# A change to a kernel

A Trainium2 kernel in raw Bass. Each change is traced through the code before it is run; then its result is given, and at the end why.

## The inputs

From the reference program:

~~~python
D_MODEL = 1024
BATCH = 1
SEQ = 512
DEPTH = 2
GRID_W = 64
CTX_LEN = 256
N_EVEN = (DEPTH + 1) // 2
N_ODD = DEPTH // 2
EPS = 1e-6
ML_HEADS = 4
ML_DK = 64
ML_DV = 128
ML_CHUNK = 64
SC_WIDTH = D_MODEL // 2
CONV_K = 3
HYB_SIZES = (ML_HEADS * ML_DK, ML_HEADS * ML_DK, ML_HEADS * ML_DV, ML_HEADS * ML_DV, 4 * ML_HEADS, SC_WIDTH, SC_WIDTH, SC_WIDTH)
HYB_IN = sum(HYB_SIZES)
HYB_OUT = ML_HEADS * ML_DV + SC_WIDTH
ATT_HEADS = 16
KV_HEADS = 4
HEAD_DIM = 64
ATT_IN = (ATT_HEADS + 2 * KV_HEADS) * HEAD_DIM
Q_BLOCK = 128
ROPE_THETA = 10000.0
MLP_HIDDEN = 4 * D_MODEL
MEM_LEN = 256
ROPE_THETA_2 = 500000.0
MLA_HEADS = 8
MLA_NOPE = 64
MLA_ROPE = 32
MLA_V = 64
MLA_Q_LORA = 384
MLA_KV_LORA = 256
DIFF_HEADS = 8
DIFF_D = 64
DIFF_ROT = DIFF_D // 4
MEM_HEADS = 4
MEM_HD = 128
N_BRANCH = 3
D_FF = 4 * D_MODEL
DEEPNORM_ALPHA = (2 * DEPTH) ** 0.25
DEEPNORM_BETA = (8 * DEPTH) ** -0.25
LN_EPS = 1e-5
MLA_OUT = MLA_HEADS * MLA_V
DIFF_QK = DIFF_HEADS * 2 * DIFF_D
def setup_inputs(seed=0):
    out = dict(first_inputs(seed))
    for name, value in second_inputs(seed + 1).items():
        if name != "x":
            out[name + "_2"] = value
    return out
def setup_inputs(seed=0):
    import zlib
    import numpy as np
    out = dict(_drawn_inputs(seed))
    spreads = {}
    factors = {'mlstm_norm_g': 5.931,
     'q_norm_g': 8.0,
     'k_norm_g': 8.0,
     'b_gate_2': 8.0,
     'mla_q_norm_2': 8.0,
     'mla_kv_norm_2': 8.0,
     'mla_w_uq_2': 3.527,
     'diff_lambda_2': 5.394,
     'diff_subln_2': 8.0}
    for name, (base, spread) in spreads.items():
        noise = np.random.default_rng([zlib.crc32(name.encode()), seed]).standard_normal(out[name].shape)
        drawn = base * np.exp(spread * noise) if base else spread * noise
        out[name] = __import__('jax').numpy.asarray(drawn.astype(out[name].dtype))
    for name, factor in factors.items():
        out[name] = (out[name] * factor).astype(out[name].dtype)
    return out
~~~

## The kernel

This version passes the check below. Parts that the changes do not touch are left out, as marked.

~~~python
from contextlib import ExitStack, contextmanager
import concourse.bass as bass
from concourse import mybir
F32, F32R, I32 = mybir.dt.float32, mybir.dt.float32r, mybir.dt.int32
ACT, ALU, AXX = mybir.ActivationFunctionType, mybir.AluOpType, mybir.AxisListType.X
P = 128
D, KT = 1024, 8
CTX, SEQ = 256, 512
TOK = CTX + SEQ
HALF = TOK // 2
X0 = CTX
# ... lines 12 to 19 stand in the diff
PARTS = ((0, CTX, 1), (X0, SEQ, 0))
class Count:
    def __init__(self, credit=0):
        self.base, self.k = credit, 0
# ... lines 24 to 29 stand in the diff
        self.at, self.count, self.uses = 0, Count(), [Count() for _ in range(4)]
    def take(self, pe):
        b = self.at % 4
        self.at += 1
        pe.wait_ge(self.free[b], self.uses[b].next())
        return b
    def look(self, eng):
        b = self.at % 4
        self.at += 1
        eng.wait_ge(self.done, self.count.next())
        return b
    def skip(self, n=1):
        self.at += n
        self.count.next(n)
@contextmanager
def repeat(eng, trips, tiles, n_tiles, counts=(), chain=None):
    shape = ((1, n_tiles),) if isinstance(n_tiles, int) else n_tiles
    if tiles.free is None:
        pairs = [(tiles.count, sum(t * n for t, n in shape))]
    else:
        pairs = [(tiles.uses[b], sum(t * ((n - b + 3) // 4) for t, n in shape)) for b in range(4)]
    pairs += list(counts)
    if chain:
        pairs.append((chain[1], chain[2]))
    starts = [(c.base, c.k) for c, _ in pairs]
    tiles.at = 0
    eng.sem_inc(tiles.entered, 1)
    with eng.Fori(0, trips) as i:
        for (c, s), (b, k) in zip(pairs, starts):
            c.base, c.k = b + k + i * s, 0
        yield i
        if chain:
            eng.wait_ge(chain[0], chain[1].base + chain[1].k)
            assert chain[1].k < chain[2], chain[1].k
            eng.sem_inc(chain[0], chain[2] - chain[1].k)
            chain[1].k = chain[2]
        for c, s in pairs:
            assert c.k == s, (c.k, s, [x is c for x, _ in pairs].index(True), len(pairs))
    tiles.at = 0
    for (c, s), (b, k) in zip(pairs, starts):
        c.base, c.k = b, k + trips * s
def build(nc, a, out, n_blocks, extra):
    with ExitStack() as ctx:
        def sb(name, shape, dt=F32):
            return ctx.enter_context(nc.sbuf_tensor(name, shape, dt))
        def sem(name):
            return ctx.enter_context(nc.semaphore(name))
        psum = ctx.enter_context(nc.psum_tensor("psum", [P, 8, 512], F32))
        X = sb("X", [P, KT, TOK])
        Hh, Hl = sb("Hh", [P, KT, TOK], F32R), sb("Hl", [P, KT, TOK], F32R)
        Gh, Gl = sb("Gh", [P, KT, TOK], F32R), sb("Gl", [P, KT, TOK], F32R)
        raw = sb("raw", [P, 2, WORDS])
        Wh, Wl = sb("Wh", [P, 2, WORDS], F32R), sb("Wl", [P, 2, WORDS], F32R)
        M = sb("M", [P, 4096])
        hand = sb("hand", [P, 2, 512])
        Ph, Pl = sb("Ph", [P, 2, 512], F32R), sb("Pl", [P, 2, 512], F32R)
        Qh, Ql = sb("Qh", [P, 512], F32R), sb("Ql", [P, 512], F32R)
        Kh, Kl = sb("Kh", [P, TOK], F32R), sb("Kl", [P, TOK], F32R)
        Vh, Vl = sb("Vh", [P, 6, P], F32R), sb("Vl", [P, 6, P], F32R)
        diag = sb("diag", [P, 4, P], F32R)
        S0, S1 = sb("S0", [P, 512]), sb("S1", [P, 512])
# ... lines 91 to 102 stand in the diff
        arow = M[:, 3328:4096]
        w_landed = [sem("w_landed0"), sem("w_landed1")]
        w_high, w_low = sem("w_high"), sem("w_low")
        tile_done = sem("tile_done")
        bank_free = [sem(f"bank_free{b}") for b in range(4)]
        acc_done, acc_free = sem("acc_done"), sem("acc_free")
        handed, hand_free = sem("handed"), sem("hand_free")
        v_chain, a_chain = sem("v_chain"), sem("a_chain")
        for_pe, for_act = sem("for_pe"), sem("for_act")
# ... lines 112 to 149 stand in the diff
        @block.gpsimd
        def _(pool):
            pool.sem_inc(w_low, 2)
            with pool.Fori(0, n_blocks // 2) as i:
                for s in range(2):
# ... lines 155 to 161 stand in the diff
                            ("qg", 1), ("kg", 1), ("inv", 2), ("sign", 2))),
                     (LVEC, (("b_gate", 24), ("mla_q", 3), ("mla_kv", 2), ("subln", 1), ("ln1_g", 8), ("ln1_b", 8),
                             ("ln2_g", 8), ("ln2_b", 8), ("lam", 4), ("lam0", 1), ("lam1", 1)))):
    at = 0
    for name, width in items:
# ... lines 167 to 169 left out
NVEC, NLVEC = VEC[None], LVEC[None]
# ... lines 171 to 189 left out
def act_program(nc, block, v, n_blocks, extra):
    X, M, hand, raw, Wh, psum, vec, lvec, sc, tab = (v[n] for n in ("X", "M", "hand", "raw", "Wh", "psum", "vec", "lvec", "sc", "tab"))
    S0, S1, D32 = v["S0"], v["S1"], v["D32"]
    handed, hand_free, a_chain, for_act = v["handed"], v["hand_free"], v["a_chain"], v["for_act"]
    @block.scalar
    def _(act):
        tiles = Tiles(v["tile_done"], v["loops_entered"])
        blocks, landed = [0], [Count(), Count()]
        slots, given, wants, own = [0], Count(), Count(), Count()
        p_slot, pv = [0], Count()
        def next_weights():
            s = blocks[0] % 2
            blocks[0] += 1
            act.wait_ge(v["w_landed"][s], landed[s].next(16))
            act.activation(Wh[:, s], raw[:, s], ACT.Copy).then_inc(v["w_high"], 1)
        def give(src, func, n, p=slice(0, P), pieces=None, **kw):
            s = slots[0] % 2
            slots[0] += 1
            act.wait_ge(hand_free, given.next())
# ... lines 209 to 213 left out
        def from_bank(b, n, func, p=slice(0, P), **kw):
            give(psum[p, b, 0:n], func, n, p, **kw)
        def loop(trips, n_tiles, n_blocks, n_hand, n_wants, n_pv=0):
            assert n_blocks % 2 == 0 and (n_hand + n_pv) % 2 == 0
            counts = [(landed[0], 8 * n_blocks), (landed[1], 8 * n_blocks), (given, n_hand), (wants, n_wants), (pv, n_pv)]
            return repeat(act, trips, tiles, n_tiles, counts)
        def used(n=1):
            for _ in range(n):
# ... lines 222 to 234 stand in the diff
            shift = 0 if which == 0 else 3
            for i, (t0, n, k) in enumerate((t0, n, k) for t0, n in segs for k in range(KT)):
                act.wait_ge(for_act, wants.next())
                for lo, hi, c in parts_of(t0, n):
                    last = act.activation(v["Hh"][:, k, lo:hi], tab[:, i % 2 * SEQ + lo - t0:i % 2 * SEQ + hi - t0],
                                          ACT.Identity, bias=v["mod"][:, 6 * layer + shift, k, c:c + 1])
                last.then_inc(handed, 1)
        def shifted_layer_norm(bcol, to_h):
            for k in range(KT):
                act.wait_ge(for_act, wants.next())
                T, bias = M[:, k * SEQ:(k + 1) * SEQ], v["lvec"][:, bcol + k:bcol + k + 1]
                if to_h:
                    act.activation(v["Hh"][:, k, X0:TOK], T, ACT.Identity, bias=bias)
                act.activation(X[:, k, X0:TOK], T, ACT.Identity, bias=bias).then_inc(handed, 1)
# ... lines 249 to 258 left out
        def attend(nk, keys_per, scale, ahead=None):
# ... lines 260 to 262 left out
            for kt in range(nk):
                b = tiles.look(act)
                act.wait_ge(v["acc_done"], pv.next())
# ... lines 266 to 269 left out
                act.activation(hand[:, s], psum[:, b, :], ACT.Exp, scale=scale).then_inc(handed, 1)
# ... lines 271 to 274 left out
            last.then_inc(handed, 1)
        def last_weights():
            if extra:
                act.wait_ge(v["w_low"], n_blocks - extra + 1)
                next_weights()
# ... lines 280 to 289 stand in the diff
            act.wait_ge(for_act, wants.next())
            act.activation(tab[0:4, 0:TOK], tab[0:4, 0:TOK], ACT.Exp, scale=-1.0).then_inc(a_chain, 1)
            act.wait_ge(a_chain, own.next())
            give(tab[0:4, 0:512], ACT.Ln, 512, slice(0, 4), bias=sc[0:4, 62:63])
            give(tab[0:4, 512:TOK], ACT.Ln, TOK - 512, slice(0, 4), bias=sc[0:4, 62:63])
# ... lines 295 to 303 stand in the diff
                    act.wait_ge(for_act, wants.next())
                    for d in dirs:
                        lo, hi, dg = ml_range(group, kt, d)
                        S, j = (S0, 0) if d == "f" else (S1, 1)
                        bias = dict(bias=v["acol"][:, j, kt, h:h + 1])
# ... lines 309 to 316 left out
                    tiles.skip(1)
                    pv.next(len(dirs))
                act.wait_ge(for_act, wants.next())
                for j in range(2):
                    give(psum[:, 6 + j, 0:n], ACT.Abs, n)
# ... lines 322 to 333 stand in the diff
        shifted_rms(ALL_SEGS, 0, 1)
        mlp(ALL_SEGS)
        norm(ALL_SEGS)
        shifted_rms(ALL_SEGS, 1, 0)
        act.wait_ge(for_act, wants.next())
        act.dma_start(M[:, 0:1024], v["a"]["axial"]).then_inc(v["layer_loaded"], 16)
# ... lines 340 to 358 left out
        act.wait_ge(for_act, wants.next())
        act.dma_start(M[:, 0:512].bitcast(I32), v["a"]["pos"]).then_inc(v["layer_loaded"], 16)
        for j in range(2):
            for t in (2 * j + 1, 2 * j):
                act.wait_ge(for_act, wants.next())
                act.activation(tab[:, t * 512:(t + 1) * 512], S0[:], ACT.Sin).then_inc(v["sines"], 1)
        act.wait_ge(for_act, wants.next())
# ... lines 366 to 374 left out
def second_act(act, v, tiles, used, give, from_bank, loop, norm, mlp, attend, sums, shifted_layer_norm, wants):
    lvec, sc, psum = v["lvec"], v["sc"], v["psum"]
# ... lines 377 to 386 left out
    for _ in range(6):
# ... lines 388 to 390 left out
        from_bank(tiles.look(act), SEQ, ACT.Sqrt, scale=1.0 / n, bias=sc[:, 60:61])
    with loop(4, 24, 2, 0, 0, 8):
        for _ in range(2):
# ... lines 394 to 399 left out
        from_bank(tiles.look(act), SEQ, ACT.Sqrt, scale=1.0 / 128, bias=sc[:, 61:62])
    def diff_head(first=False, last=False):
        def ahead(c):
# ... lines 403 to 406 left out
            if c == 0 and not first:
                act.wait_ge(v["for_act"], wants.next())
# ... lines 409 to 417 left out
        for _ in range(2):
# ... lines 419 to 423 left out
        for _ in range(2):
# ... lines 425 to 431 left out
    norm(X_SEGS, mean=True)
    shifted_layer_norm(LVEC["ln1_b"], True)
    mlp(X_SEGS)
    norm(X_SEGS, mean=True)
    shifted_layer_norm(LVEC["ln2_b"], False)
def pe_program(nc, block, v, n_blocks):
    Hh, Hl, Gh, Gl, Wh, Wl = (v[n] for n in ("Hh", "Hl", "Gh", "Gl", "Wh", "Wl"))
    Ph, Pl, Qh, Ql, Kh, Kl, Vh, Vl = (v[n] for n in ("Ph", "Pl", "Qh", "Ql", "Kh", "Kl", "Vh", "Vl"))
    psum, S0, S1, M, tab, diag, onesr = (v[n] for n in ("psum", "S0", "S1", "M", "tab", "diag", "onesr"))
    ones, bones, ident, rot0, rot1, rot2 = (v[n] for n in ("ones", "bones", "ident", "rot0", "rot1", "rot2"))
    @block.tensor
    def _(pe):
        tiles = Tiles(v["tile_done"], v["loops_entered"], v["bank_free"])
        n_block, low, ready, acc = [0], Count(2), Count(), Count()
        p_slot = [0]
        def weights(width=P):
            s = n_block[0] % 2
            n_block[0] += 1
            pe.wait_ge(v["w_low"], low.next())
            return tuple(w[:, s].rearrange("p (k m) -> p k m", m=width) for w in (Wh, Wl))
        def loop(trips, n_tiles, n_blocks, n_ready, n_acc=0):
            return repeat(pe, trips, tiles, n_tiles, [(low, n_blocks), (ready, n_ready), (acc, n_acc)])
        def wait_ready(n=1):
            pe.wait_ge(v["for_pe"], ready.next(n))
# ... lines 456 to 459 left out
        def project(w, cols, act, t0, n, per_k=None, ks=range(KT), m=P):
            b = tiles.take(pe)
            for k in ks:
                if per_k:
                    wait_ready(per_k)
                mm = mm3(psum[0:m, b, 0:n], (w[0][:, k, cols], w[1][:, k, cols]),
                         (act[0][:, k, t0:t0 + n], act[1][:, k, t0:t0 + n]), k == ks[0], k == ks[-1])
            mm.then_inc(v["tile_done"], 1)
        def project_tokens(w, cols, act_tile, token_tiles, ks=range(KT)):
            b = tiles.take(pe)
            n = cols.stop - cols.start
            for i, tt in enumerate(token_tiles):
                for k in ks:
                    mm = mm3(psum[:, b, i * n:(i + 1) * n], (act_tile(0, k, tt), act_tile(1, k, tt)),
                             (w[0][:, k, cols], w[1][:, k, cols]), k == ks[0], k == ks[-1])
            mm.then_inc(v["tile_done"], 1)
        def exact(dst_rows, n, lhsT, rhs):
            b = tiles.take(pe)
            pe.matmul(psum[0:dst_rows, b, 0:n], lhsT, rhs, start=True, stop=True).then_inc(v["tile_done"], 1)
        H, G = (Hh, Hl), (Gh, Gl)
        def stats(segs, mean=False):
# ... lines 481 to 497 left out
        def attend(rows, nk, keys_per, accs, wait_acc=True, ahead=None):
            width = nk * P // keys_per
            for qb in range(4):
                for c in range(keys_per):
                    b = tiles.take(pe)
                    pe.matmul(psum[:, b, 0:width], Qh[rows, qb * P:(qb + 1) * P], Kh[rows, c * width:(c + 1) * width],
                              start=True, stop=True).then_inc(v["tile_done"], 1)
# ... lines 505 to 507 left out
            def scores(kt):
# ... lines 509 to 511 left out
                pe.matmul(psum[:, b, :], onesr[:], diag[:].rearrange("p b q -> p (b q)"), start=False,
                          stop=True).then_inc(v["tile_done"], 1)
            for kt in range(min(2, nk)):
                scores(kt)
            for kt in range(nk):
# ... lines 517 to 519 left out
                if kt == 0 and wait_acc:
                    pe.wait_ge(v["acc_free"], acc.next())
# ... lines 522 to 525 left out
                mm = mm3(psum[:, accs[0], :], val, (Ph[:, s], Pl[:, s]), first, last)
                if len(accs) == 2:
                    pe.matmul(psum[:, accs[1], :], onesr[:], Ph[:, s], start=first, stop=False)
                    mm = pe.matmul(psum[:, accs[1], :], onesr[:], Pl[:, s], start=False, stop=last)
                mm.then_inc(v["acc_done"], 1)
        def h_tokens(part, k, tt):
# ... lines 532 to 553 stand in the diff
            project(w, slice(0, P), H, t0, n, per_k=1)
        for d in range(2):
            wait_ready()
            b = tiles.take(pe)
            for tt in range(6):
# ... lines 559 to 571 stand in the diff
                for d in range(2):
                    exact(P, n, v["selh"][0:4, :], M[0:4, d * TOK + g0:d * TOK + g0 + n])
                pend = []
                started = set()
                steps = ML_KEYS[group]
                total = sum(len(dirs) for _, dirs in steps)
                pe.wait_ge(v["acc_free"], acc.next())
                def values(kt, d, count):
# ... lines 580 to 583 left out
                    lo, hi, _ = ml_range(group, kt, d)
# ... lines 585 to 590 left out
                for kt, dirs in steps + ((None, ""),):
                    if kt is not None:
                        b = tiles.take(pe)
                        keys = slice(kt * P, (kt + 1) * P)
                        mm3(psum[:, b, 0:n], (Kh[0:64, keys], Kl[0:64, keys]), (q7[0][:, g0:g0 + n], q7[1][:, g0:g0 + n]),
                            True, True).then_inc(v["tile_done"], 1)
# ... lines 597 to 600 left out
                for d in range(2):
                    exact(P, n, v["selh"][0:4, :], M[0:4, (2 + d) * TOK + g0:(2 + d) * TOK + g0 + n])
            wait_ready()
            for j in range(2):
                exact(P, HALF, ones, tab[:, 1280 + j * HALF:1280 + (j + 1) * HALF])
            for _ in range(4):
# ... lines 607 to 612 stand in the diff
            for t0, n in ALL_SEGS:
                project(w, slice(0, P), G, t0, n)
        stats(ALL_SEGS)
        wait_ready(2 * KT)
        mlp(ALL_SEGS)
# ... lines 618 to 650 left out
        with loop(2, SECOND_TILES, 162, SECOND_READY, 4 + 8 + 4):
# ... lines 652 to 665 left out
            with loop(4, 24, 2, 2 * 7, 1):
                for e in range(2):
# ... lines 668 to 672 left out
                    for k in range(3):
                        mm = mm3(psum[0:96, b, :], (uq[0][:, k], uq[1][:, k]), cq[k], k == 0, k == 2)
                    mm.then_inc(v["tile_done"], 1)
                    b = tiles.take(pe)
                    out = psum[:, b, :].rearrange("p (a t) -> p a t", a=2)
                    for k in range(2):
                        mm = mm3(out, (ukv[0][:, k], ukv[1][:, k]), ckv[k], k == 0, k == 1)
                    mm.then_inc(v["tile_done"], 1)
# ... lines 681 to 736 left out
        for _ in range(2 if paired else 1):
# ... lines 738 to 746 left out
def dve_program(nc, block, v, a, out):
    X, M, tab, hand, psum, S0, S1 = (v[n] for n in ("X", "M", "tab", "hand", "psum", "S0", "S1"))
    Hh, Hl, Gh, Gl, Kh, Kl, Qh, Ql, Vh, Vl, Ph, Pl = (v[n] for n in ("Hh", "Hl", "Gh", "Gl", "Kh", "Kl", "Qh", "Ql", "Vh", "Vl", "Ph", "Pl"))
    vec, lvec, mod, sc, ident, ones, diag, acol = (v[n] for n in ("vec", "lvec", "mod", "sc", "ident", "ones", "diag", "acol"))
    D32, selh, masks, arow = v["D32"], v["selh"], v["masks"], v["arow"]
    chain_sem = v["v_chain"]
    @block.vector
    def _(dve):
        tiles = Tiles(v["tile_done"], v["loops_entered"])
        chain, took, pv = Count(), Count(), Count()
        slot, p_slot = [0], [0]
        A = sc[:, 0:16]
        def do(ins):
            ins.then_inc(chain_sem, 1)
            dve.wait_ge(chain_sem, chain.next())
        def tt(dst, x, y, op):
            do(dve.tensor_tensor(dst, x, y, op))
        def ts(dst, x, s0, op0, s1=None, op1=None):
            do(dve.tensor_scalar(dst, x, s0, s1, op0, op1) if op1 else dve.tensor_scalar(dst, x, s0, None, op0))
        def stt(dst, x, s, y, op0, op1):
            do(dve.scalar_tensor_tensor(out=dst, in0=x, scalar=s, in1=y, op0=op0, op1=op1))
        def cp(dst, x):
            do(dve.tensor_copy(dst, x))
# ... lines 770 to 775 left out
        def take(n, p=slice(0, P)):
            dve.wait_ge(v["handed"], took.next())
            s = slot[0] % 2
            slot[0] += 1
            return hand[p, s, 0:n]
        def give_back():
            dve.sem_inc(v["hand_free"], 1)
        def look():
            b = tiles.look(dve)
            return b
        def free(b):
            dve.sem_inc(v["bank_free"][b], 1)
        def for_pe():
            dve.sem_inc(v["for_pe"], 1)
        def for_act():
            dve.sem_inc(v["for_act"], 1)
        def loop(trips, n_tiles, n_hand, n_pv=0, links=512):
            return repeat(dve, trips, tiles, n_tiles, [(took, n_hand), (pv, n_pv)], (chain_sem, chain, links))
        def rstd_of(dst, n, p=slice(0, P)):
            do(dve.reciprocal(dst, take(n, p)))
            give_back()
        def bank_rstd(dst, n):
# ... lines 798 to 810 stand in the diff
                    sq = take(n)
                    if k == 0:
                        cp(S[:, 0:n], sq)
                    else:
# ... lines 815 to 820 stand in the diff
                for k in range(KT + 1):
                    if k < KT:
                        for lo, hi, c in parts_of(t0, n):
                            stt(T[k % 2][:, lo - t0:hi - t0], X[:, k, lo:hi], A[:, 8 * c + k:8 * c + k + 1],
                                (S0, S1)[j][:, lo - t0:hi - t0], ALU.mult, ALU.mult)
                        for_act()
                    if k > 0:
                        dve.wait_ge(v["handed"], took.next())
                        for lo, hi, c in parts_of(t0, n):
                            stt(Hl[:, k - 1, lo:hi], T[(k - 1) % 2][:, lo - t0:hi - t0], mod[:, 6 * layer + shift, k - 1, c:c + 1],
                                Hh[:, k - 1, lo:hi].bitcast(F32), ALU.add, ALU.subtract)
                        for_pe()
        def layer_norm(gcol, bcol, to_h):
# ... lines 834 to 854 left out
            T = lambda k: M[:, k * SEQ:(k + 1) * SEQ]
            for k in range(KT + 1):
# ... lines 857 to 859 left out
                if k > 0:
                    dve.wait_ge(v["handed"], took.next())
# ... lines 862 to 888 left out
        def probabilities(n=SEQ, lo=0, hi=SEQ, times=None):
            dve.wait_ge(v["acc_done"], pv.next())
# ... lines 891 to 900 left out
        def attend(nk, keys_per, ahead=None):
            width = nk * P // keys_per
            open_bank = None
            for i in range(4 * keys_per):
                b = look()
                dve.tensor_reduce(sc[:, 20 + i:21 + i], psum[:, b, 0:width], AXX, ALU.max).then_inc(chain_sem, 1)
# ... lines 907 to 918 left out
            dve.scalar_tensor_tensor(out=diag[:], in0=ident.unsqueeze(1).broadcast_to([P, 4, P]), scalar=-1.0,
                                     in1=maxima.unsqueeze(2).broadcast_to([P, 4, P]), op0=ALU.mult,
                                     op1=ALU.mult).then_inc(v["for_pe"], 1)
            if ahead:
                ahead()
            for kt in range(nk):
# ... lines 925 to 930 left out
                dve.tensor_tensor(Pl[:, s], e, Ph[:, s].bitcast(F32), ALU.subtract).then_inc(v["for_pe"], 1)
        def reciprocal_sums():
            dve.wait_ge(v["handed"], took.next())
            do(dve.reciprocal(S0[:], S0[:]))
        def heads_of_64(tile):
# ... lines 936 to 938 left out
            dve.sem_inc(v["acc_free"], 1)
# ... lines 940 to 947 left out
        dve.wait_ge(v["loaded"], 64)
        dve.sem_inc(v["acc_done"], 2)
        dve.sem_inc(v["acc_free"], 1)
        for b in range(4):
            free(b)
# ... lines 953 to 978 stand in the diff
            for j in range(2):
                c = slice(j * HALF, (j + 1) * HALF)
                ts(f[:, c], psum[64 * d + 32:64 * d + 36, gb[j], 0:HALF], vec[0:4, VEC["gate_b"] + 2 * d + 1:VEC["gate_b"] + 2 * d + 2], ALU.add)
                ts(arow[0:4, c], psum[64 * d:64 * d + 4, gb[j], 0:HALF], vec[0:4, VEC["gate_b"] + 2 * d:VEC["gate_b"] + 2 * d + 1], ALU.add)
            stt(t0, f, -1.0, f, ALU.mult, ALU.max)
# ... lines 984 to 988 left out
            R = M[0:4, d * TOK:(d + 1) * TOK]
# ... lines 990 to 1004 left out
            for_act()
            b = look()
            cp(acol[:, d], psum[:, b, 0:24].rearrange("p (t h) -> p t h", h=4))
            free(b)
            dve.wait_ge(v["rows_done"], d + 1)
# ... lines 1010 to 1015 stand in the diff
                b = look()
                c = slice(t0_, t0_ + n)
                ts(S0[0:64, 0:n], psum[0:64, b, 0:n], 0.125, ALU.mult)
                split(Gh[0:64, 7, c], Gl[0:64, 7, c], S0[0:64, 0:n])
# ... lines 1020 to 1027 stand in the diff
                    b = look()
                    cp(S[:, 0:n], psum[:, b, 0:n])
                    free(b)
                for kt, dirs in ML_KEYS[group]:
                    for d in dirs:
                        j = "fb".index(d)
# ... lines 1034 to 1038 left out
                    for d in dirs:
                        lo, hi, _ = ml_range(group, kt, d)
# ... lines 1041 to 1045 left out
                T = tab[:, 0:n]
                for j in range(2):
# ... lines 1048 to 1056 left out
                    else:
                        tt(T, psum[:, 5, 0:n], T, ALU.mult)
                        tt(H32, H32, T, ALU.add)
                dve.sem_inc(v["acc_free"], 1)
            tt(sq, h32, h32, ALU.mult)
# ... lines 1062 to 1080 stand in the diff
                b = look()
                for lo, hi, c in parts_of(t0_, n):
# ... lines 1083 to 1088 stand in the diff
                yy = y[:, p0:p0 + pn]
                ts(yy, cu[:, off - 1:off - 1 + pn], w[0], ALU.mult)
                stt(yy, cu[:, off:off + pn], w[1], yy, ALU.mult, ALU.add)
                stt(yy, cu[:, off + 1:off + 1 + pn], w[2], yy, ALU.mult, ALU.add)
            for t0_, n in ALL_SEGS:
                b = look()
                yy = y[:, t0_:t0_ + n]
# ... lines 1096 to 1101 stand in the diff
        mlp(ALL_SEGS, 5)
        rms(ALL_SEGS, 1, 0)
        for_act()
        dve.wait_ge(v["layer_loaded"], 16)
        cosA, sinA = M[:, 0:SEQ], M[:, SEQ:2 * SEQ]
# ... lines 1107 to 1181 left out
        dve.sem_inc(v["layer_used"], 1)
        with loop(2, SECOND_TILES, 192 + 4 + 8 + 2 * KT, 8 * 4 + 16 * 4 + 4 * 2, links=8192) as l:
# ... lines 1184 to 1219 left out
            T, R = M[:, 5 * SEQ:6 * SEQ], (M[:, 6 * SEQ:7 * SEQ], M[:, 7 * SEQ:8 * SEQ])
# ... lines 1221 to 1279 left out
            def diff_head(before=None, last=False):
# ... lines 1281 to 1299 left out
                for r in (0, 64):
                    rows = slice(r, r + 64)
                    tt(S1[rows, :], psum[rows, 4, :], S0[0:64, :], ALU.mult)
                for r in (0, 64):
                    rows = slice(r, r + 64)
                    tt(hand[rows, slot[0] % 2, :], psum[rows, 6, :], S0[64:128, :], ALU.mult)
                dve.sem_inc(v["acc_free"], 1)
# ... lines 1307 to 1319 left out
            with loop(2, 18, 4, 4) as i:
                for e in range(2):
# ... lines 1322 to 1333 left out
                    dve.sem_inc(v["acc_free"], 1)
# ... lines 1335 to 1347 left out
            dve.sem_inc(v["layer_used"], 1)
# ... lines 1349 to 1352 left out
def weight_blocks(w):
    import numpy as np
    def block(m, cols, rows=slice(None), width=P):
# ... lines 1356 to 1358 left out
        return block(np.concatenate(cols, axis=1), 0)
# ... lines 1360 to 1393 left out
    for l in range(2):
# ... lines 1395 to 1418 left out
        for m in range(KT):
            yield block(w["w_out_2"][l], m * P)
        yield from mlp(w["mlp_w1_2"][l], w["mlp_w2_2"][l])
def shape_constants():
    import math
# ... lines 1424 to 1429 stand in the diff
    const[f, 3, f ^ 16] = 1.0
    rope = np.arange(16)
    const[64 + rope, 4, 80 + rope] = const[80 + rope, 4, 64 + rope] = 1.0
    for c in (0, 64):
        e = np.arange(8)
        const[c + e, 5, c + 8 + e] = const[c + 8 + e, 5, c + e] = 1.0
    masks = np.zeros((P, 2, P), np.float32)
# ... lines 1437 to 1443 left out
    axial = np.concatenate([np.cos(angle), np.sin(angle) * sign], axis=1).astype(np.float32)
    def factors(rot):
        return np.float32(500000.0) ** (-np.arange(0, rot, 2, dtype=np.float32) / np.float32(rot))
    inv2, sign2 = np.zeros((P, 2), np.float32), np.ones((P, 2), np.float32)
    inv2[64:80, 0] = inv2[80:96, 0] = factors(32)
    sign2[64:80, 0] = -1.0
    for c in (0, 64):
# ... lines 1451 to 1457 stand in the diff
    from concourse.bass_utils import run_bass_kernel_spmd
    w = {n: np.asarray(x) for n, x in inputs.items()}
    const, masks, axial, inv2, sign2, lam0 = shape_constants()
    f32 = np.float32
    vec = np.zeros((P, NVEC), f32)
# ... lines 1463 to 1481 left out
    ada = w["ada_w"].reshape(2, KT, P, 6 * KT, P).transpose(0, 3, 2, 1, 4).reshape(ADA_BLOCKS, P, WORDS)
    blocks = list(weight_blocks(w))
    extra = len(blocks) % 2
    blocks += [blocks[-1]] * (2 + extra)
    arrays = {
        "wstream": np.stack(blocks), "ada": np.ascontiguousarray(ada), "const": const, "masks": masks, "axial": axial,
        "vec": vec, "lvec": lvec,
        "xT": np.ascontiguousarray(w["x"][0].T), "ctxT": np.ascontiguousarray(w["ctx"][0].T),
# ... lines 1490 to 1496 stand in the diff
    r = run_bass_kernel_spmd(nc, [{"in_" + n: x for n, x in arrays.items()}], core_ids=[0])
    return np.ascontiguousarray(r.results[0]["out"].T)[None]
~~~

## The check

Each version is built for the chip and then run in the instruction-level simulator with its race detector on. The run must end, and the outputs must be finite and agree with the reference within bounds. A version can fail by a data race, a semaphore race, a deadlock, NaN or inf, wrong values, a read of memory that it has not written, or a refusal by the build. The simulator fills memory that was never written with NaN and refuses most reads of bytes that still belong to an earlier tile.

## Change 1, to the kernel above

~~~diff
--- before.py
+++ after.py
@@ -12,8 +12,10 @@
 EPS, LN_EPS = 1e-6, 1e-5
 ML_HEADS, ML_DV = 4, 128
 ALPHA = (2 * 2) ** 0.25
-CONST_COLS = 6 * P
+CONST_COLS = 6 * P + 2
 ADA_BLOCKS = 2 * 6 * KT
+ADA_FIRST = 2 * KT
+ADA_SLOTS = 3
 WORDS = 1024
 ALL_SEGS = ((0, HALF), (HALF, HALF))
 X_SEGS = ((X0, SEQ),)
@@ -24,6 +26,9 @@
     def next(self, n=1):
         self.k += n
         return self.base + self.k
+def ada_tiles(point):
+    q = ADA_FIRST // 2 + point
+    return (point > 0 and q - 1 < ADA_BLOCKS // 2) + (q < ADA_BLOCKS // 2)
 class Tiles:
     def __init__(self, done, entered, free=None):
         self.done, self.entered, self.free = done, entered, free
@@ -91,12 +96,16 @@
         tab = sb("tab", [P, 4 * SEQ])
         const = sb("const", [P, CONST_COLS])
         ident, ones, bones, rot0, rot1, rot2 = (const[:, i * P:(i + 1) * P] for i in range(6))
+        groups_to_rows = const[:, 6 * P:6 * P + 2]
         onesr = sb("onesr", [P, P], F32R)
         vec = sb("vec", [P, NVEC])
         lvec = sb("lvec", [P, NLVEC])
         mod = sb("mod", [P, 12, KT, 2])
         sc = sb("sc", [P, 64])
         acol = sb("acol", [P, 2, 6, 4])
+        silu = sb("silu", [P, KT, 32])
+        ada_sum = sb("ada_sum", [P, 2, 2 * P])
+        stage = sb("stage", [P, ADA_SLOTS, WORDS])
         D32 = tab[:, 1280:1536].rearrange("p (d t) -> p d t", d=2)
         selh = tab[:, 1536:1664]
         masks = M[:, 3072:3328].rearrange("p (d t) -> p d t", d=2)
@@ -112,38 +121,46 @@
         loaded, layer_loaded, stored = sem("loaded"), sem("layer_loaded"), sem("stored")
         masks_loaded = sem("masks_loaded")
         ada_landed = [sem(f"ada_landed{s}") for s in range(4)]
+        stage_landed = [sem(f"stage_landed{s}") for s in range(ADA_SLOTS)]
+        ada_used, ada_summed = sem("ada_used"), sem("ada_summed")
         x_final, loops_entered = sem("x_final"), sem("loops_entered")
         layer_used, rows_done, sines = sem("layer_used"), sem("rows_done"), sem("sines")
         block = ctx.enter_context(nc.Block())
+        ada_read = []
         names = dict(locals())
+        pe_program(nc, block, names, n_blocks)
         @block.sync
         def _(sp):
-            def load_ada(slot, n):
-                sp.dma_start(M[:, slot * WORDS:(slot + 1) * WORDS], a["ada"][n, :, :]).then_inc(ada_landed[slot], 16)
             sp.dma_start(const[:], a["const"]).then_inc(loaded, 16)
             sp.dma_start(vec[:], a["vec"]).then_inc(loaded, 16)
-            for s in range(4):
-                load_ada(s, s)
             for dst, src in ((X[:, :, 0:CTX], a["ctxT"].rearrange("(k p) t -> p k t", p=P)),
                              (X[:, :, X0:TOK], a["xT"].rearrange("(k p) t -> p k t", p=P))):
                 sp.dma_start(dst, src).then_inc(loaded, 16)
+            for n in range(ADA_FIRST):
+                if n >= 4:
+                    sp.wait_ge(*ada_read[n - 4])
+                s = n % 4
+                sp.dma_start(M[:, s * WORDS:(s + 1) * WORDS], a["ada"][n, :, :]).then_inc(ada_landed[s], 16)
             for s in range(2):
                 sp.dma_start(raw[:, s], a["wstream"][s, :, :]).then_inc(w_landed[s], 16)
-            def next_four(i, four):
-                for s in range(4):
-                    m = 4 * four + s
-                    sp.wait_ge(tile_done, 16 * i + max(1, 2 * m))
-                    load_ada(s, 8 * i + m + 4)
-            with sp.Fori(0, ADA_BLOCKS // 8 - 1) as i:
-                for four in range(2):
-                    next_four(i, four)
-            next_four(ADA_BLOCKS // 8 - 1, 0)
-            sp.wait_ge(tile_done, 2 * ADA_BLOCKS)
+            sp.wait_ge(*ada_read[ADA_FIRST - 1])
             sp.dma_start(M[:, 3072:3328], a["masks"]).then_inc(masks_loaded, 16)
-            with sp.Fori(1, n_blocks // 2) as i:
+            def load_weights(i, s):
+                sp.wait_ge(w_low, 2 * i + s + 1)
+                sp.dma_start(raw[:, s], a["wstream"][2 * i + s, :, :]).then_inc(w_landed[s], 16)
+            staged = ADA_FIRST
+            for n in range(2, 28):
+                while staged < ADA_BLOCKS and staged - ADA_FIRST - ADA_SLOTS < 4 * (n - 2):
+                    if staged >= ADA_FIRST + ADA_SLOTS:
+                        sp.wait_ge(*ada_read[staged - ADA_SLOTS])
+                    s = staged % ADA_SLOTS
+                    sp.dma_start(stage[:, s], a["ada"][staged, :, :]).then_inc(stage_landed[s], 16)
+                    staged += 1
+                load_weights(n // 2, n % 2)
+            assert staged == ADA_BLOCKS
+            with sp.Fori(14, n_blocks // 2) as i:
                 for s in range(2):
-                    sp.wait_ge(w_low, 2 * i + s + 1)
-                    sp.dma_start(raw[:, s], a["wstream"][2 * i + s, :, :]).then_inc(w_landed[s], 16)
+                    load_weights(i, s)
             sp.wait_ge(x_final, 1)
             sp.dma_start(out.rearrange("(k p) t -> p k t", p=P), X[:, :, X0:TOK]).then_inc(stored, 16)
             sp.wait_ge(stored, 16)
@@ -155,7 +172,6 @@
                     pool.wait_ge(w_high, 2 * i + s + 1)
                     pool.tensor_tensor(Wl[:, s], raw[:, s], Wh[:, s].bitcast(F32), ALU.subtract).then_inc(w_low, 1)
         act_program(nc, block, names, n_blocks, extra)
-        pe_program(nc, block, names, n_blocks)
         dve_program(nc, block, names, a, out)
 VEC, LVEC = {}, {}
 for table, items in ((VEC, (("cc", 16), ("ada_b", 96), ("n1g", 16), ("n2g", 16), ("gate_b", 4), ("mg", 4), ("conv_w", 12),
@@ -222,13 +238,23 @@
                 b = tiles.look(act)
             next_weights()
             return b
-        def norm(segs, mean=False):
-            if mean:
-                from_bank(tiles.look(act), segs[0][1], ACT.Copy, scale=1.0 / D)
-            act.wait_ge(for_act, wants.next())
+        def used_beside_ada(n, point):
+            for _ in range(n):
+                b = tiles.look(act)
+                tiles.skip(ada_tiles(point))
+                point += 1
+            next_weights()
+            return point
+        def squares(segs):
             for t0, n in segs:
                 for k in range(KT):
                     give(X[:, k, t0:t0 + n], ACT.Square, n)
+        def norm(segs, mean=False, squared=False):
+            if mean:
+                from_bank(tiles.look(act), segs[0][1], ACT.Copy, scale=1.0 / D)
+            if not squared:
+                act.wait_ge(for_act, wants.next())
+                squares(segs)
             for t0, n in segs:
                 from_bank(tiles.look(act), n, ACT.Sqrt, scale=1.0 / D, bias=sc[:, 60 + mean:61 + mean])
         def shifted_rms(segs, layer, which):
@@ -280,10 +306,11 @@
         act.wait_ge(v["loaded"], 64)
         act.sem_inc(hand_free, 2)
         give(vec[:, 0:16], ACT.Sigmoid, 16)
+        squares(ALL_SEGS)
+        tiles.skip(ADA_FIRST)
         next_weights()
         next_weights()
-        tiles.skip(2 * ADA_BLOCKS)
-        norm(ALL_SEGS)
+        norm(ALL_SEGS, squared=True)
         shifted_rms(ALL_SEGS, 0, 0)
         used(2)
         for d in range(2):
@@ -295,9 +322,10 @@
             act.wait_ge(for_act, wants.next())
             act.activation(M[0:4, (2 + d) * TOK:(3 + d) * TOK], tab[0:4, 0:TOK], ACT.Exp, scale=-1.0).then_inc(v["rows_done"], 1)
             tiles.skip(1)
+        point = 0
         for h in range(ML_HEADS):
-            used(2)
-            used(2)
+            point = used_beside_ada(2, point)
+            point = used_beside_ada(2, point)
             for group, n in ((0, CTX), (1, SEQ)):
                 tiles.skip(2)
                 for kt, dirs in ML_KEYS[group]:
@@ -322,12 +350,13 @@
                 tiles.skip(2)
             for _ in range(2):
                 from_bank(tiles.look(act), HALF, ACT.Sqrt, scale=1.0 / ML_DV, bias=sc[:, 60:61])
-            b0, b1 = tiles.look(act), tiles.look(act)
+            for _ in range(2):
+                from_bank(tiles.look(act), HALF, ACT.Sigmoid)
+                tiles.skip(ada_tiles(point))
+                point += 1
             next_weights()
-            from_bank(b0, HALF, ACT.Sigmoid)
-            from_bank(b1, HALF, ACT.Sigmoid)
             for _ in range(3):
-                used(2)
+                point = used_beside_ada(2, point)
         for m in range(KT):
             used(2)
         norm(ALL_SEGS)
@@ -532,22 +561,48 @@
             return H[part][:, k, tt * P:(tt + 1) * P]
         pe.wait_ge(v["loaded"], 64)
         wait_ready()
-        silu = v["sc"][:, 0:16].rearrange("p (k c) -> p k c", c=2)
-        landed = [Count() for _ in range(4)]
-        with repeat(pe, ADA_BLOCKS // 8, tiles, 16, [(c, 32) for c in landed] + [(ready, 8)]):
-            for m in range(9):
-                if m < 8:
-                    pe.wait_ge(v["ada_landed"][m % 4], landed[m % 4].next(16))
-                    w = M[:, m % 4 * WORDS:(m % 4 + 1) * WORDS].rearrange("p (k m) -> p k m", m=P)
-                    b = tiles.take(pe)
-                    for k in range(KT):
-                        mm = pe.matmul(psum[0:2, b, 0:P], silu[:, k, :], w[:, k, :], start=k == 0, stop=k == KT - 1)
+        silu, ada_sum = v["silu"], v["ada_sum"]
+        ada_landed, stage_landed = [Count() for _ in range(4)], [Count() for _ in range(ADA_SLOTS)]
+        used_blocks, summed = Count(), Count()
+        def ada_products(q):
+            b = tiles.take(pe)
+            for j in range(2):
+                n = 2 * q + j
+                if n < ADA_FIRST:
+                    s = n % 4
+                    pe.wait_ge(v["ada_landed"][s], ada_landed[s].next(16))
+                    w = M[:, s * WORDS:(s + 1) * WORDS]
+                else:
+                    s = n % ADA_SLOTS
+                    pe.wait_ge(v["stage_landed"][s], stage_landed[s].next(16))
+                    w = v["stage"][:, s]
+                w = w.rearrange("p (k m) -> p k m", m=P)
+                for k in range(KT):
+                    rows = slice(32 * (k % 4), 32 * (k % 4) + 32)
+                    mm = pe.matmul(psum[rows, b, j * P:(j + 1) * P], silu[:, k, :], w[:, k, :], start=k < 4, stop=k >= 4)
+                if j == 0:
+                    mm.then_inc(v["ada_used"], 1)
+                    v["ada_read"].append((v["ada_used"], used_blocks.next()))
+                else:
                     mm.then_inc(v["tile_done"], 1)
-                if m > 0:
-                    b = tiles.take(pe)
-                    wait_ready()
-                    rows = S0[0:2, (m - 1) % 2 * P:((m - 1) % 2 + 1) * P]
-                    pe.matmul(psum[:, b, 0:2], rows, ident[0:2, 0:2], start=True, stop=True).then_inc(v["tile_done"], 1)
+                    v["ada_read"].append((v["tile_done"], tiles.at))
+        def ada_columns(q):
+            b = tiles.take(pe)
+            pe.wait_ge(v["ada_summed"], summed.next())
+            for j in range(2):
+                mm = pe.matmul(psum[:, b, 2 * j:2 * j + 2], ada_sum[:, q % 2, j * P:(j + 1) * P], v["groups_to_rows"],
+                               start=True, stop=True)
+            mm.then_inc(v["tile_done"], 1)
+        def ada(point):
+            if point > 0 and ADA_FIRST // 2 + point - 1 < ADA_BLOCKS // 2:
+                ada_columns(ADA_FIRST // 2 + point - 1)
+            if ADA_FIRST // 2 + point < ADA_BLOCKS // 2:
+                ada_products(ADA_FIRST // 2 + point)
+        for q in range(ADA_FIRST // 2):
+            ada_products(q)
+            if q > 0:
+                ada_columns(q - 1)
+        ada_columns(ADA_FIRST // 2 - 1)
         stats(ALL_SEGS)
         w = weights()
         for t0, n in ALL_SEGS:
@@ -559,13 +614,18 @@
                 mm = pe.matmul(psum[:, b, 4 * tt:4 * tt + 4], v["arow"][0:4, tt * P:(tt + 1) * P], ident[0:4, 0:4], start=True, stop=True)
             mm.then_inc(v["tile_done"], 1)
         pe.wait_ge(v["rows_done"], 2)
+        point = 0
         for h in range(ML_HEADS):
             w = weights()
             for t0, n in ALL_SEGS:
                 project(w, slice(0, P), H, t0, n)
+                ada(point)
+                point += 1
             w = weights()
-            project_tokens(w, slice(0, P), h_tokens, range(0, 4))
-            project_tokens(w, slice(0, P), h_tokens, range(4, 6))
+            for token_tiles in (range(0, 4), range(4, 6)):
+                project_tokens(w, slice(0, P), h_tokens, token_tiles)
+                ada(point)
+                point += 1
             wait_ready()
             q7 = (Gh[0:64, 7], Gl[0:64, 7])
             for group, g0, n in ((0, 0, CTX), (1, X0, SEQ)):
@@ -607,6 +667,8 @@
                 w = weights()
                 for t0, n in ALL_SEGS:
                     project(w, slice(0, P), H, t0, n)
+                    ada(point)
+                    point += 1
         wait_ready()
         for m in range(KT):
             w = weights()
@@ -798,13 +860,7 @@
             b = look()
             rstd_of(dst, n)
             free(b)
-        def rms(segs, layer, which):
-            shift, scale = (0, 1) if which == 0 else (3, 4)
-            T = (tab[:, 0:SEQ], tab[:, SEQ:2 * SEQ])
-            g0 = VEC[("n1g", "n2g")[which]] + 8 * layer
-            for c in range(2):
-                stt(A[:, 8 * c:8 * c + 8], mod[:, 6 * layer + scale, :, c], 1.0, vec[:, g0:g0 + 8], ALU.add, ALU.mult)
-            for_act()
+        def sum_squares(segs):
             for j, (t0, n) in enumerate(segs):
                 S = (S0, S1)[j]
                 for k in range(KT):
@@ -815,6 +871,15 @@
                         tt(S[:, 0:n], S[:, 0:n], sq, ALU.add)
                     give_back()
                 for_pe()
+        def rms(segs, layer, which, summed=False):
+            shift, scale = (0, 1) if which == 0 else (3, 4)
+            T = (tab[:, 0:SEQ], tab[:, SEQ:2 * SEQ])
+            g0 = VEC[("n1g", "n2g")[which]] + 8 * layer
+            for c in range(2):
+                stt(A[:, 8 * c:8 * c + 8], mod[:, 6 * layer + scale, :, c], 1.0, vec[:, g0:g0 + 8], ALU.add, ALU.mult)
+            if not summed:
+                for_act()
+                sum_squares(segs)
             for j, (t0, n) in enumerate(segs):
                 bank_rstd((S0, S1)[j][:, 0:n], n)
             for j, (t0, n) in enumerate(segs):
@@ -953,26 +1018,38 @@
         cp(v["onesr"][:], ones)
         for i, c in enumerate((EPS, LN_EPS, 1.0)):
             do(dve.memset(sc[:, 60 + i:61 + i], c))
+        do(dve.memset(v["silu"][:], 0.0))
         sg = take(16)
-        tt(sc[:, 0:16], vec[:, 0:16], sg, ALU.mult)
+        tt(v["silu"][:, :, 0:2], vec[:, 0:16].rearrange("p (k c) -> p k c", c=2), sg.rearrange("p (k c) -> p k c", c=2), ALU.mult)
         give_back()
         for_pe()
-        with loop(ADA_BLOCKS // 8, 16, 0, links=32) as i:
-            for m in range(9):
-                if m < 8:
-                    b = look()
-                    cp(S0[0:2, m % 2 * P:(m % 2 + 1) * P], psum[0:2, b, 0:P])
-                    free(b)
-                    for_pe()
-                if m > 0:
-                    b = look()
-                    at = VEC["ada_b"] + m - 1
-                    ts(mod[:, i, m - 1, :], psum[:, b, 0:2], vec[:, bass.ds(i * 8 + at, 1)], ALU.add)
-                    free(b)
+        sum_squares(ALL_SEGS)
+        def sum_ada(q):
+            b = look()
+            cp(v["ada_sum"][:, q % 2, :], psum[:, b, 0:2 * P])
+            free(b)
+            dve.sem_inc(v["ada_summed"], 1)
+        def keep_ada(q):
+            b = look()
+            i, m = q // 4, 2 * (q % 4)
+            at = VEC["ada_b"] + 8 * i + m
+            tt(mod[:, i, m:m + 2, :], psum[:, b, 0:4].rearrange("p (m c) -> p m c", c=2),
+               vec[:, at:at + 2].unsqueeze(2).broadcast_to([P, 2, 2]), ALU.add)
+            free(b)
+        def ada(point):
+            if point > 0 and ADA_FIRST // 2 + point - 1 < ADA_BLOCKS // 2:
+                keep_ada(ADA_FIRST // 2 + point - 1)
+            if ADA_FIRST // 2 + point < ADA_BLOCKS // 2:
+                sum_ada(ADA_FIRST // 2 + point)
+        for q in range(ADA_FIRST // 2):
+            sum_ada(q)
+            if q > 0:
+                keep_ada(q - 1)
+        keep_ada(ADA_FIRST // 2 - 1)
         def finish():
             dve.sem_inc(v["x_final"], 1)
         dve.wait_ge(v["masks_loaded"], 16)
-        rms(ALL_SEGS, 0, 0)
+        rms(ALL_SEGS, 0, 0, summed=True)
         t0, f = tab[0:4, 0:TOK], tab[0:4, TOK:2 * TOK]
         gb = [look(), look()]
         for d in range(2):
@@ -1010,6 +1087,7 @@
         for b in gb:
             free(b)
         h32, sq = tab[:, 512:1280], tab[:, 1280:2048]
+        point = 0
         for h in range(ML_HEADS):
             ts(selh[0:4, :], ones[0:4, :], ident[0:4, h:h + 1], ALU.mult)
             for j, (t0_, n) in enumerate(ALL_SEGS):
@@ -1020,8 +1098,13 @@
                 cp(S0[0:64, 0:n], psum[64:128, b, 0:n])
                 split(Kh[0:64, c], Kl[0:64, c], S0[0:64, 0:n])
                 free(b)
+                ada(point)
+                point += 1
             values(look(), 0, 4, P)
+            ada(point)
             values(look(), 4, 2, P)
+            ada(point + 1)
+            point += 2
             for_pe()
             for group, g0, n in ((0, 0, CTX), (1, X0, SEQ)):
                 for S in (S0, S1):
@@ -1062,19 +1145,23 @@
             for_pe()
             for j in range(2):
                 bank_rstd((S0, S1)[j][:, 0:HALF], HALF)
-            ob = [look(), look()]
             for j in range(2):
                 hj = h32[:, j * HALF:(j + 1) * HALF]
                 stt(hj, hj, vec[:, VEC["mg"] + h:VEC["mg"] + h + 1], (S0, S1)[j][:, 0:HALF], ALU.mult, ALU.mult)
+                b = look()
                 tt(hj, hj, take(HALF), ALU.mult)
                 give_back()
-                free(ob[j])
+                free(b)
+                ada(point)
+                point += 1
             split(Gh[:, h, :], Gl[:, h, :], h32)
             cu, y = tab[:, 0:TOK + 4], tab[:, TOK + 4:2 * TOK + 4]
             for j in range(2):
                 b = look()
                 cp((S0, S1)[j][:, 0:HALF], psum[:, b, 0:HALF])
                 free(b)
+                ada(point)
+                point += 1
             for c in (0, CTX + 1, CTX + 2, TOK + 3):
                 do(dve.memset(cu[:, c:c + 1], 0.0))
             for j, (t0_, n) in enumerate(ALL_SEGS):
@@ -1083,6 +1170,8 @@
                     off = 1 if c == 1 else 3
                     tt(cu[:, lo + off:hi + off], psum[:, b, lo - t0_:hi - t0_], (S0, S1)[j][:, lo - t0_:hi - t0_], ALU.mult)
                 free(b)
+                ada(point)
+                point += 1
             for p0, pn, c in PARTS:
                 off = p0 + (1 if c == 1 else 3)
                 w = [vec[:, VEC["conv_w"] + 4 * i + h:VEC["conv_w"] + 4 * i + h + 1] for i in range(3)]
@@ -1096,6 +1185,8 @@
                 tt(yy, psum[:, b, 0:n], yy, ALU.mult)
                 free(b)
                 split(Gh[:, 4 + h, t0_:t0_ + n], Gl[:, 4 + h, t0_:t0_ + n], yy)
+                ada(point)
+                point += 1
         for_pe()
         add_gated(ALL_SEGS, 2)
         rms(ALL_SEGS, 0, 1)
@@ -1424,6 +1515,9 @@
     import numpy as np
     f = np.arange(P)
     const = np.zeros((P, 6, P), np.float32)
+    to_rows = np.zeros((P, 2), np.float32)
+    for c in range(2):
+        to_rows[c::32, c] = 1.0
     const[:, 0] = np.eye(P)
     const[:, 1] = 1.0
     const[:, 2] = f[:, None] // 64 == f[None, :] // 64
@@ -1451,7 +1545,7 @@
         inv2[c:c + 8, 1] = inv2[c + 8:c + 16, 1] = factors(16)
         sign2[c:c + 8, 1] = -1.0
     lam0 = [0.8 - 0.6 * math.exp(-0.3 * l) for l in range(2)]
-    return const.reshape(P, -1), masks.reshape(P, -1), axial, inv2, sign2, lam0
+    return np.concatenate([const.reshape(P, -1), to_rows], axis=1), masks.reshape(P, -1), axial, inv2, sign2, lam0
 def kernel(**inputs):
     import numpy as np
     import concourse.bacc as bacc
@@ -1490,7 +1584,7 @@
         "memT": np.ascontiguousarray(w["mem_2"][0].T),
         "pos": np.ascontiguousarray(np.broadcast_to(w["positions_2"].astype(np.int32), (P, SEQ))),
     }
-    nc = bacc.Bacc("TRN2", target_bir_lowering=False, num_devices=1)
+    nc = bacc.Bacc("TRN2", target_bir_lowering=False, num_devices=1, dynamic_dma_scratch_size=1024)
     a = {n: nc.dram_tensor("in_" + n, x.shape, mybir.dt.from_np(x.dtype), kind="ExternalInput").ap() for n, x in arrays.items()}
     out = nc.dram_tensor("out", (D, SEQ), F32, kind="ExternalOutput").ap()
     build(nc, a, out, len(blocks), extra)
~~~

### Trace

1. Hunks in diff order.
 - Constants: `CONST_COLS` 768→770, `ADA_FIRST`=16, `ADA_SLOTS`=3. `ada_tiles` is added.
 - New SBUF: `silu`, `ada_sum`, `stage`, view `groups_to_rows`. New semaphores: `stage_landed` x3, `ada_used`, `ada_summed`.
 - Sync program: 16 ada blocks through M, 80 through `stage`, weight blocks 2..27 unrolled. `pe_program` is built first so that `ada_read` is filled.
 - ACT: squares moved early, `tiles.skip(16)`, skips beside projections, sigmoid gives moved before `next_weights()`.
 - PE: ada products into four quadrants, a column matmul, `ada(point)` after each projection.
 - DVE: `sum_squares` split out, `sum_ada`/`keep_ada`, points inside the head loop.
 - Host: `to_rows`, `dynamic_dma_scratch_size=1024`.

2. Does SBUF still fit? Bytes per partition: X and H/G 122880; raw, Wh, Wl 24576 (147456); M 16384 (163840); hand 4096, Ph/Pl 8192 (176128); Q 4096, K 6144, V 6144 (192512); diag 2048, S0/S1 4096 (198656); tab 8192 (206848); const 3080, onesr 512 (210440); mod 768, sc 256, acol 192 (211656); silu 1024, ada_sum 2048, stage 12288 (227016); vec 170 columns 680, lvec 68 columns 272: 227968. Active space is 229376; less 1024 of scratch that is 228352. The margin is at most 384 bytes. Rounding const, vec and lvec up to 64 bytes costs 128. The passing version is 212600 + 16384 = 228984, margin at most 392, so the sum agrees with it. No Pool DMA is printed, so the SWDGE carveout has no printed user. It fits.

3. Are the product matmuls right? `rows = slice(32 * (k % 4), ...)`, `start=k < 4`. Stationary `silu[:, k, :]` is [128,32], moving `w[:, k, :]` [128,128], output [32,128] at partition 0/32/64/96. The Trainium skill's tensor page allows column tiles at those four starts. k=0..3 each clear one quadrant, k=4..7 add to them. For j=1 the start clears bits over the whole bank in that quadrant; only bits go, j=0 is already complete and its data stay, as the PSUM page says. Hence all 128 partitions x 256 columns are written before `cp(v["ada_sum"]..., psum[:, b, 0:2 * P])`.

4. Do the sums come out? `silu` is zeroed, then columns 0:2 filled, so row 32g+c of the sum holds a part for c. `to_rows[c::32, c] = 1` adds the four groups. lhsT `ada_sum[..]` [128,128] times [128,2] gives [128 outputs, c]. `keep_ada` stores columns (m c) into `mod[:, i, m:m+2, :]`, i=q//4, m=2(q%4); bias column 8i+m. For q=7: i=1, m=6, block 14,15. Indexing agrees. One PSUM operand and one SBUF operand are legal for VectorE.

5. Tile order. First phase PE: p0, p1, c0, p2, c1, ... p7, c6, c7: 16 tiles. DVE: sum0, sum1, keep0, ... sum7, keep6, keep7. ACT skips 16. In a head: PE gives 2 points for qk, 2 for tokens, and 8 in the four blocks: 12; 48 in all. DVE has 2+2+2+2+2+2; ACT 2+2+2+6. Each point is columns(q-1) then products(q), `ada_tiles` counting the same. point 0: one tile; point 39: q=47, two; point 40: only columns 47; point 41: q-1=48, none. They agree.

6. `ada_read`: for odd n the value is `tiles.at`. Is it an absolute tile_done count? `repeat` sets at to 0, but the ada `repeat` is gone and the head loop is a Python loop, so no loop precedes these points. p7 gives at=14. The tile_done increment sits on the last matmul, and matmuls complete in program order, so 14 means all M reads are done. Then masks may overwrite slot 3, and DVE waits `masks_loaded`.

7. Buffers. M: block n waits `ada_read[n - 4]`, same slot. Stage: block 16 uses slot 16%3=1 on both sides; 19 waits for 16. Each slot has at most one DMA in flight, so a 16-step wait on `ada_landed`/`stage_landed` is met by its own DMA only. `ada_sum[q%2]`: before sum(q), keep(q-2) has looked at columns(q-2), in both phases. `ada_summed` follows `cp`, which waits on the chain.

8. Can the sync queue deadlock? At n it stages up to block 18+4(n-2), waiting `ada_read[15+4(n-2)]`, then loads weight n. n=2: blocks 16..18, no ada wait. n=3: 19..22, waits up to block 19, which belongs to weight block 1 (points 0,1: blocks 16..19). General: waits for the points of weight block n-2 only, whose weights were issued earlier. n=21: staged below 95; n=22: reaches 96; the assert holds. ACT after block m blocks on weight m+2, needing block m's points. Those need DVE sums up to the preceding point. For m=3 the preceding sums need the sigmoid hands; the change gives both before `next_weights()`. For m=2,4,5,6 DVE's printed lines take nothing from ACT between. The cycle does not close.

9. Does moving the squares upset counts? ACT gives 1+16 hands; DVE takes 16 columns of sg, then 16 in `sum_squares`. ACT with `squared=True` omits one `wants`; DVE with `summed=True` omits one `for_act()`. for_pe: one for silu, two for the sums; PE takes one before the products, and `stats` (body left out) takes the rest as it did. S0 and S1 are not used by the new ada code between, so the sums survive until `stats`. X is covered by `loaded` 64.

10. Is `mod` ready for each reader? rms(0,0) reads mod 1 and 0: blocks 0..15, kept by q=7. `add_gated(ALL_SEGS, 2)` needs q 8..11, kept by point 4; the last, q=47, is kept at point 40, before point 47 ends. A is `sc[:, 0:16]`, which silu no longer shares.

11. Banks and weights. Each ada tile takes a bank through `bank_free` and DVE frees it after a completed read; ACT only skips these. `used_beside_ada` looks at both projection tiles before overwriting Wh, so PE has finished with that slot. In the sigmoid block DVE frees b only after taking the hand. No collision appears.

12. Names: `names` is taken after `ada_read`; silu, stage, groups_to_rows, ada_used and ada_summed all precede it. Host const is [P,770], matching the tile. `load_weights` covers n=2..27, then `Fori(14, ...)` goes on at 28.

13. Weighing: no fault followed to a failure. The riskiest new access is the staged DMA over a slot PE may be reading; `sp.wait_ge(*ada_read[staged - ADA_SLOTS])` closes it. Remaining doubt lies in the margin of at most 384 bytes, the output at partition 96 and left-out lines. A pass is expected.

Verdict before the run: it passes the check (chance of passing: 83 in 100).

### Result

The version passed the check. It also gave the right result on a Trainium2 chip.

## Why change 1 passed

A near version deadlocked:

~~~text
DeadlockException: Deadlock detected!
simulate(): machine quiescent with 11 timeline(s) still parked — deadlock:
  Core 0: PE waits for DVE, DVE waits for PE.
  The program has branches, so an instruction said to be still to come may never run.
  Core 0: PE is stuck at I-845 (EventSemaphore, just before kernel.py:596): bank_free0 (Sem105) is 14 and must be >= 15. DVE I-14509 (EventSemaphore, just before kernel.py:834) would add 1, but comes 1 instruction after I-14507, where DVE is stuck; 137 more instructions would add to it.
[cut]
~~~

From that version to this one:

~~~diff
--- before.py
+++ after.py
@@ -351,12 +351,9 @@
             for _ in range(2):
                 from_bank(tiles.look(act), HALF, ACT.Sqrt, scale=1.0 / ML_DV, bias=sc[:, 60:61])
-            b0 = tiles.look(act)
-            tiles.skip(ada_tiles(point))
-            b1 = tiles.look(act)
-            tiles.skip(ada_tiles(point + 1))
-            point += 2
+            for _ in range(2):
+                from_bank(tiles.look(act), HALF, ACT.Sigmoid)
+                tiles.skip(ada_tiles(point))
+                point += 1
             next_weights()
-            from_bank(b0, HALF, ACT.Sigmoid)
-            from_bank(b1, HALF, ACT.Sigmoid)
             for _ in range(3):
                 point = used_beside_ada(2, point)
@@ -1149,15 +1146,13 @@
             for j in range(2):
                 bank_rstd((S0, S1)[j][:, 0:HALF], HALF)
-            ob = []
-            for j in range(2):
-                ob.append(look())
-                ada(point)
-                point += 1
             for j in range(2):
                 hj = h32[:, j * HALF:(j + 1) * HALF]
                 stt(hj, hj, vec[:, VEC["mg"] + h:VEC["mg"] + h + 1], (S0, S1)[j][:, 0:HALF], ALU.mult, ALU.mult)
+                b = look()
                 tt(hj, hj, take(HALF), ALU.mult)
                 give_back()
-                free(ob[j])
+                free(b)
+                ada(point)
+                point += 1
             split(Gh[:, h, :], Gl[:, h, :], h32)
             cu, y = tab[:, 0:TOK + 4], tab[:, TOK + 4:2 * TOK + 4]
~~~

The weak place is the four-bank ring. PE takes a bank with `pe.wait_ge(self.free[b], self.uses[b].next())`, and each of points 4 and 5 puts a column tile and a product tile behind a sigmoid tile. The tile four after the first sigmoid tile is the column tile of point 5, in the same bank.

The near version looked at both sigmoid tiles and ran both `ada` calls before any `free(ob[j])`. PE needed the first tile's bank for that column tile; DVE waited for the tile in `keep_ada`. The message fits: `bank_free0` is 14 and must be at least 15. DVE's nearest increment, I-14509, is likely the `free(b)` of that unmade column tile, since it precedes `free(ob[0])` in the code.

This version does `free(b)` before `ada(point)`. On ACT, both sigmoids now come before `next_weights()`. The weight wanted there, block 5, is issued only after `ada_read` for ada block 27, the product of point 5. That product needs a bank which DVE frees after `take(HALF)`, so the old ACT order with the new DVE order would close another cycle (not run).

The earlier kernel also held two banks, but put no ada tiles between. The rule comes from the code, and the message confirms it.

The trace in hindsight. Step 8 decided most: it saw that the sums before weight block 5 need the sigmoid hands and that ACT gives both before `next_weights()`. The bank ring, where the near version broke, was not run by hand; step 11 only noted that DVE "frees b only after taking the hand" and never asked which bank is held across an `ada` call, so the main risk closed half. Steps 8 and 9 lean on left-out bodies (`values`, `split`, `stats`). The result settles the doubts about the spare bytes and the output at partition 96; the chip gave the right result too.

To carry over. When tiles are interleaved into a ring of banks, list which earlier tile owns the bank of each new one, and check that the consumer frees it before it waits for the new tile. When a weight load is tied to those tiles, check that the engine waiting for it has already handed over what the consumer needs.
